# A change to a kernel

A Trainium2 kernel in raw Bass. Each change is traced through the code before it is run; then its result is given, and at the end why.

## The inputs

From the reference program:

~~~python
D_MODEL = 1024
BATCH = 1
SEQ = 1024
DEPTH = 1
D_MIX = D_MODEL
D_POOL = D_MIX // 2
D_CONV = D_MIX - D_POOL
POOL_WINDOWS = (2, 4, 8, 16)
N_POOL_GROUPS = len(POOL_WINDOWS)
POOL_GROUP = D_POOL // N_POOL_GROUPS
CONV_WIDTH = 31
N_CONV_HEADS = 4
CONV_HEAD = D_CONV // N_CONV_HEADS
D_IN = D_POOL + 2 * D_CONV
N_GROUPS = 4
EXPERTS_PER_GROUP = 8
N_EXPERTS = N_GROUPS * EXPERTS_PER_GROUP
TOP_K_FINE = 2
D_EXPERT = D_MODEL // 2
MOE_BLOCK = 128
D_PLE = 256
LN_EPS = 1e-5
DN_ALPHA = (2 * DEPTH) ** 0.25
DN_BETA = (8 * DEPTH) ** -0.25
kernel_name = "hybrid_pool_conv_hmoe_deepnorm"
_drawn_inputs = setup_inputs
def setup_inputs(seed: int = 0) -> dict:
    key = jax.random.key(seed)
    k = jax.random.split(key, 26)
    f32 = jnp.float32
    nrm = lambda kk, shape, s: jax.random.normal(kk, shape, f32) * s
    L = DEPTH
    return {
        "x": nrm(k[0], (BATCH, SEQ, D_MODEL), 1.0),
        "p": nrm(k[1], (DEPTH, BATCH, SEQ, D_PLE), 1.0),
        "w_in": nrm(k[2], (L, D_MODEL, D_IN), D_MODEL ** -0.5),
        "w_pool_mix": nrm(k[3], (L, N_POOL_GROUPS, POOL_GROUP, POOL_GROUP), POOL_GROUP ** -0.5),
        "pool_scale": 1.0 + nrm(k[4], (L, D_POOL), 0.1),
        "w_dw": nrm(k[5], (L, CONV_WIDTH, D_CONV), CONV_WIDTH ** -0.5),
        "b_dw": nrm(k[6], (L, D_CONV), 0.01),
        "conv_ln_g": 1.0 + nrm(k[7], (L, D_CONV), 0.05),
        "conv_ln_b": nrm(k[8], (L, D_CONV), 0.01),
        "w_out": nrm(k[9], (L, D_MIX, D_MODEL), D_MIX ** -0.5 * DN_BETA),
        "ln1_g": 1.0 + nrm(k[10], (L, D_MODEL), 0.05),
        "ln1_b": nrm(k[11], (L, D_MODEL), 0.01),
        "w_coarse": nrm(k[12], (L, D_MODEL, N_GROUPS), D_MODEL ** -0.5),
        "b_coarse": nrm(k[13], (L, N_GROUPS), 0.01),
        "w_fine": nrm(k[14], (L, D_MODEL, N_EXPERTS), D_MODEL ** -0.5),
        "b_fine": nrm(k[15], (L, N_EXPERTS), 0.01),
        "w_gate": nrm(k[16], (L, N_EXPERTS, D_MODEL, D_EXPERT), D_MODEL ** -0.5),
        "w_up": nrm(k[17], (L, N_EXPERTS, D_MODEL, D_EXPERT), D_MODEL ** -0.5),
        "w_down": nrm(k[18], (L, N_EXPERTS, D_EXPERT, D_MODEL), D_EXPERT ** -0.5 * DN_BETA),
        "ln2_g": 1.0 + nrm(k[19], (L, D_MODEL), 0.05),
        "ln2_b": nrm(k[20], (L, D_MODEL), 0.01),
        "w_ple_proj": nrm(k[21], (L, D_PLE, D_MODEL), D_PLE ** -0.5 * DN_BETA),
        "w_ple_gate": nrm(k[22], (L, D_MODEL, D_MODEL), D_MODEL ** -0.5),
        "ln3_g": 1.0 + nrm(k[23], (L, D_MODEL), 0.05),
        "ln3_b": nrm(k[24], (L, D_MODEL), 0.01),
    }
def setup_inputs(seed=0):
    import zlib
    import numpy as np
    out = dict(_drawn_inputs(seed))
    spreads = {}
    factors = {'b_dw': 8.0,
     'conv_ln_g': 3.51,
     'conv_ln_b': 23.682,
     'ln1_b': 4.179,
     'b_coarse': 25.034,
     'b_fine': 25.139,
     'ln2_b': 6.087,
     'ln3_b': 5.698}
    for name, (base, spread) in spreads.items():
        noise = np.random.default_rng([zlib.crc32(name.encode()), seed]).standard_normal(out[name].shape)
        drawn = base * np.exp(spread * noise) if base else spread * noise
        out[name] = __import__('jax').numpy.asarray(drawn.astype(out[name].dtype))
    for name, factor in factors.items():
        out[name] = (out[name] * factor).astype(out[name].dtype)
    return out
~~~

## The kernel

This version passes the check below. Parts that the changes do not touch are left out, as marked.

~~~python
import concourse.bass as bass
from concourse import mybir
from contextlib import ExitStack
P = 128
def build_block(nc, x, p, w_in, w_pool_mix, pool_scale, w_dw, b_dw, conv_ln_g, conv_ln_b, w_out,
                ln1_g, ln1_b, w_coarse, b_coarse, w_fine, b_fine, w_gate, w_up, w_down,
                ln2_g, ln2_b, w_ple_proj, w_ple_gate, ln3_g, ln3_b, out, *debug):
    f32, f32r, i32 = mybir.dt.float32, mybir.dt.float32r, mybir.dt.int32
    ALU, ACT, AX = mybir.AluOpType, mybir.ActivationFunctionType, mybir.AxisListType
    ADD, SUB, MUL = ALU.add, ALU.subtract, ALU.mult
    _, S, D = x.shape
    TT = S // P
    KC = D // P
    HALF = S // 2
    DEPTH = p.shape[0]
    DP = p.shape[3]
    KP = DP // P
    NPG = w_pool_mix.shape[1]
    DPOOL = NPG * P
    DCONV = w_dw.shape[2]
    HEADS = DCONV // P
    TAPS = w_dw.shape[1]
    WINDOWS = [2 << g for g in range(NPG)]
    NG = w_coarse.shape[2]
    NE = w_fine.shape[2]
    EG = NE // NG
    NR = NG + NE
    FE = w_gate.shape[3]
    KF = FE // P
    KH = KC // 2
    BT = 64
    MAXB = 64
    IN_FLIGHT = 3
    SLOTS = 3
    ROUND = NG * SLOTS
    NG_TURN = ROUND // NG
    ALPHA = float((2 * DEPTH) ** 0.25)
    EPS = 1e-5
    BIG = 8192.0
    NPRM = TAPS + 4
    PAD = TAPS - 1
    WPAD = 16
    ctx = ExitStack()
    with ctx:
        RING = 16512
        GU = KC * 2 * FE * 4
        WD = KF * D * 4
        SLOT = GU + WD
        FIX = RING + SLOTS * SLOT
        def at(name, shape, dt, offset):
            return nc.alloc_sbuf_tensor_at(name, shape, dt, offset=offset)
# ... lines 52 to 54 left out
        def fix(name, shape, dt=f32):
            size = 4
            for n in shape[1:]:
                size *= n
            a = at(name, shape, dt, top[0])
            top[0] += (size + 31) // 32 * 32
            return a
        xh = fix("xh", [P, TT, D])
# ... lines 63 to 65 left out
        before = fix("before", [P, P])
        prm = fix("prm", [P, HEADS, NPRM])
        wr = fix("wr", [P, KC, NR])
        rbias = fix("rbias", [P, NR])
        io64 = fix("io64", [P, MAXB])
        iolo = fix("iolo", [P, P])
        tokA = fix("tokA", [P, 2, TT])
        tokB = fix("tokB", [P, 2, TT])
        halfv = fix("halfv", [P, 1])
        thr = fix("thr", [P, S // BT])
        rev4 = fix("rev4", [P, NG])
        rev8 = fix("rev8", [P, EG])
        rcnt = fix("rcnt", [P, WPAD])
        epsv = fix("epsv", [P, 1])
# ... lines 80 to 86 stand in the diff
        sidx = fix("sidx", [P, 1], i32)
        SCR = top[0]
        SCR_END = 229368
        xTh = at("xTh", [P, KC, S], f32r, RING)
        xTl = at("xTl", [P, KC, S], f32r, RING + SLOT)
        mixT = at("mixT", [P, KC, S], f32, RING + 2 * SLOT)
        P0, P1, P2 = (RING + s * SLOT + GU for s in range(SLOTS))
        wch = [at(f"wch{j}", [P, KC, P], f32r, P0 + j * 4096) for j in range(3)]
        wcl = [at(f"wcl{j}", [P, KC, P], f32r, (P0 + 3 * 4096, P1, P1 + 4096)[j]) for j in range(3)]
        win2 = at("win2", [P, S], f32, P1 + 8192)
        win3 = at("win3", [P, S], f32, P1 + 12288)
        wcs = [at(f"wcs{j}", [P, KC, P], f32, P2 + j * 4096) for j in range(3)]
        yv = at("yv", [P, S], f32, FIX + 4 * 4096)
# ... lines 100 to 104 left out
        def scratch(name, shape, dt=f32):
            size = 4
            for n in shape[1:]:
                size *= n
            a = at(name, shape, dt, scr[0])
            scr[0] += (size + 31) // 32 * 32
            if scr[0] > SCR_END:
                raise ValueError(name)
            return a
# ... lines 114 to 130 left out
        hTt = scratch("hTt", [P, KC, P])
# ... lines 132 to 146 left out
        both = at("both", [P, TT, NE], f32, scr[0] - TT * NE * 4)
# ... lines 148 to 169 left out
        tpre = tiny("tpre", [P, TT + 1, NE])
        nbf = tiny("nbf", [P, NE])
        incl = tiny("incl", [P, NE])
        cmp16 = tiny("cmp16", [P, NE, S // BT])
# ... lines 174 to 194 stand in the diff
        pTh = [scratch(f"pTh{b}", [P, KP, P], f32r) for b in range(2)]
        pTl = [scratch(f"pTl{b}", [P, KP, P], f32r) for b in range(2)]
        turn3 = scratch("turn3", [P, 1])
        st2 = scratch("st2", [P, 2, 6])
        mv2 = scratch("mv2", [P, 2])
        st3 = scratch("st3", [P, 2, 6])
        mv3 = scratch("mv3", [P, 2])
        sd3 = scratch("sd3", [P, 2])
        ps = ctx.enter_context(nc.psum_tensor("ps", [P, 8, 512], f32))
        def bank(b, n=1):
            return ps[:, b, :] if n == 1 else ps[:, b:b + n, :].rearrange("q b n -> q (b n)")
        h_dram = nc.dram_tensor("h_dram", [2 * S, D // 2], f32, kind="Internal").ap()
        y_dram = nc.dram_tensor("y_dram", [4 * S, D // 2], f32, kind="Internal").ap()
        def sem(name):
            return ctx.enter_context(nc.semaphore(name))
# ... lines 210 to 257 left out
        ht_ready = sem("ht_ready")
        rt_done = sem("rt_done")
        lg_ready = sem("lg_ready")
# ... lines 261 to 276 left out
        part_in = [[sem(f"part_in{s}_{m}") for m in range(6)] for s in range(SLOTS)]
        gath = sem("gath")
        gidx_ready = sem("gidx_ready")
        sidx_ready = sem("sidx_ready")
        hbt_done = sem("hbt_done")
# ... lines 282 to 284 left out
        gact_ready = sem("gact_ready")
        at_done = sem("at_done")
        at_ready = sem("at_ready")
# ... lines 288 to 294 stand in the diff
        yp_in = [sem(f"yp_in{b}") for b in range(2)]
        pt_in = [sem(f"pt_in{b}") for b in range(2)]
        v2_ready = sem("v2_ready")
# ... lines 298 to 303 stand in the diff
        gate_done = sem("gate_done")
        ple_done = sem("ple_done")
        n3_ready = sem("n3_ready")
        m3_ready = sem("m3_ready")
        sig3_ready = sem("sig3_ready")
        z3_ready = sem("z3_ready")
# ... lines 310 to 314 left out
        def passes(dst, ah, al, bh, bl, first, last):
            nc.tensor.matmul(dst, ah, bh, start=first, stop=False)
# ... lines 317 to 330 left out
        def bc_row(v):
            return v.rearrange("a n -> (a n)").rearrange("(o n) -> o n", o=1).broadcast_to([P, v.shape[1]])
        @block.sync
        def _(sp):
            w_in_v = w_in[0].rearrange("(k q) n -> q k n", q=P)
            def chunk(j, i):
                sp.dma_start(wcs[j][:, :, :], w_in_v[:, :, bass.ds(chunk_col(j, i), P)]).then_inc(wc_in[j], 16)
            x_v = x[0].rearrange("(t q) d -> q t d", q=P)
            def load_x(c, done):
                sp.dma_start(xh[:, 2 * c:2 * c + 2, :], x_v[:, 2 * c:2 * c + 2, :]).then_inc(done, 16)
# ... lines 341 to 351 left out
            sp.wait_ge(wcl_ready[2], HEADS)
# ... lines 353 to 357 left out
            sp.dma_start(g1[:, :], bc_row(ln1_g)).then_inc(ln1_in, 16)
            sp.dma_start(b1[:, :], bc_row(ln1_b)).then_inc(ln1_in, 16)
            sp.dma_start(xh[:, 0:TT // 2, :], x_v[:, 0:TT // 2, :]).then_inc(x_again[0], 16)
# ... lines 361 to 363 left out
            def piece(v, s, m, turn=0):
                e, g = NG_TURN * turn + v // NG, v % NG
                if m < 4:
                    src = (wg_v, wu_v)[m % 2]
                    ks = slice(m // 2 * KH, (m // 2 + 1) * KH)
                    dst = gu_w[s][:, ks, m % 2, :]
                else:
                    src = wd_v
                    ks = slice((m - 4) * KF // 2, (m - 3) * KF // 2)
                    dst = wd_w[s][:, ks, :]
# ... lines 374 to 378 left out
            sp.wait_ge(conv_out, HEADS)
            sp.dma_start(xh[:, TT // 2:TT, :], x_v[:, TT // 2:TT, :]).then_inc(x_again[1], 16)
            h_rows = h_dram.rearrange("(t q c) n -> t q (c n)", q=P, c=2)
            def store_h(t, b, _):
                sp.wait_ge(h_ready, t + 1)
                sp.dma_start(h_rows[bass.ds(t, 1), :, :].rearrange("a q n -> (a q) n"), hb[b][:, :]).then_inc(h_stored[b], 16)
# ... lines 385 to 389 left out
            first = [(v, m) for v in range(SLOTS) for m in range(4)] + [(SLOTS - 1, 4), (SLOTS - 1, 5)]
# ... lines 391 to 397 left out
            def next_expert(v, turn):
                s, r = v % SLOTS, ROUND // SLOTS * turn + v // SLOTS
                sp_end = sp.value_load(bnd[0:1, bass.ds(ROUND * turn + v - (SLOTS - 1), 1)], min_val=1, max_val=MAXB)
                for m in range(6):
                    if m == 0:
                        sp.wait_ge(gu_done, sp_end)
                    if m == 4:
                        sp.wait_ge(down_done, sp_end)
# ... lines 406 to 409 left out
                    else:
                        sp.wait_ge(part_in[SLOTS - 1][m + 6 - IN_FLIGHT], 16 * r)
                    piece(v, s, m, turn)
            with sp.Fori(0, (NE - SLOTS) // ROUND) as turn:
                for v in range(SLOTS, SLOTS + ROUND):
# ... lines 415 to 429 stand in the diff
            out_rows = out.rearrange("a (t q) n -> (a t) q n", q=P)
            def load_tile(t, b):
# ... lines 432 to 439 stand in the diff
                    sp.wait_ge(yt_done, t + 1)
                    load_tile(t + 2, b)
                sp.wait_ge(o_ready, t + 1)
                sp.dma_start(out_rows[bass.ds(t, 1), :, :].rearrange("a q n -> (a q) n"), ob[b][:, :]).then_inc(o_stored[b], 16)
# ... lines 444 to 447 left out
        def _(pool):
            n_own = [0]
            def own(ins):
                n_own[0] += 1
                ins.then_inc(pool_own, 1)
                pool.wait_ge(pool_own, n_own[0])
# ... lines 454 to 460 left out
            pool.dma_start(wr[:, :, 0:NG], w_coarse[0].rearrange("(k q) n -> q k n", q=P)).then_inc(small_in, 16)
            pool.dma_start(wr[:, :, NG:NR], w_fine[0].rearrange("(k q) n -> q k n", q=P)).then_inc(small_in, 16)
            pool.dma_start(rbias[:, 0:NG], bc_row(b_coarse)).then_inc(small_in, 16)
            pool.dma_start(rbias[:, NG:NR], bc_row(b_fine)).then_inc(small_in, 16)
# ... lines 465 to 491 left out
            def windows(g):
                pool.wait_ge(up_ready, 2 * (g + 1))
                src, pad = upT, WPAD
# ... lines 495 to 500 left out
                while w < WINDOWS[g]:
                    dst = dsts[n % 2]
# ... lines 503 to 514 left out
                nc.gpsimd.tensor_tensor(pooled[:, :], cur_sum[:, 0:S], upT[:, WPAD:WPAD + S], SUB).then_inc(pooled_ready, 1)
# ... lines 516 to 523 left out
            for k in range(KC):
                pool.wait_ge(woh_ready, k + 1)
                nc.gpsimd.tensor_tensor(wol[:, k, :], wos[k % 2][:, :], woh[:, k, :].bitcast(f32), SUB).then_inc(wol_ready, 1)
# ... lines 527 to 533 left out
            def gather(n):
                nc.gpsimd.tensor_copy(gidx[:, :], gtab[:, bass.ds(n, 1)]).then_inc(gidx_ready, 1)
                pool.wait_ge(gidx_ready, n + 1)
                pool.reg_alu(bound, nil, 2 * S - 1, ADD)
                nc.gpsimd.indirect_dma_start(
                    out=hblk[:, :], out_offset=None, in_=h_dram,
                    in_offset=bass.IndirectOffsetOnAxis(ap=gidx[:, 0:1], axis=0),
                    bounds_check=bound, oob_is_err=False).then_inc(gath, 16)
            def scatter(n, first=False):
                if not first:
                    pool.wait_ge(scat, n * 16)
                nc.gpsimd.tensor_copy(sidx[:, :], stab[:, bass.ds(n, 1)]).then_inc(sidx_ready, 1)
                pool.wait_ge(sidx_ready, n + 1)
                pool.wait_ge(y_ready, n + 1)
                pool.reg_alu(bound, nil, 4 * S - 1, ADD)
                nc.gpsimd.indirect_dma_start(
                    out=y_dram, out_offset=bass.IndirectOffsetOnAxis(ap=sidx[:, 0:1], axis=0),
                    in_=yb[:, :], in_offset=None,
                    bounds_check=bound, oob_is_err=False).then_inc(scat, 16)
            pool.wait_ge(h_stored[0], 16 * TT // 2)
            pool.wait_ge(h_stored[1], 16 * TT // 2)
            gather(0)
# ... lines 556 to 565 stand in the diff
            def scale_shift(t, b, _):
                pool.wait_ge(n3_ready, t + 1)
                nc.gpsimd.tensor_tensor(ob[b][:, :], ob[b][:, :], g3[:, :], MUL).then_inc(m3_ready, 1)
                pool.wait_ge(m3_ready, t + 1)
                nc.gpsimd.tensor_tensor(ob[b][:, :], ob[b][:, :], b3[:, :], ADD).then_inc(o_ready, 1)
            pairs(pool, scale_shift)
        @block.scalar
        def _(act):
            CP = ACT.Copy
            def high(j, i):
                act.wait_ge(wc_in[j], 16 * (i + 1))
                nc.scalar.activation(wch[j][:, :, :], wcs[j][:, :, :], CP).then_inc(wch_ready[j], 1)
            for t in range(TT):
                act.wait_ge(xt_done, t + 1)
                nc.scalar.activation(xTh[:, :, t * P:(t + 1) * P],
                                     bank(4 + 2 * (t % 2), 2).rearrange("q (k m) -> q k m", k=KC), CP).then_inc(xh_ready, 1)
# ... lines 582 to 591 left out
            def pool_input(i, th):
# ... lines 593 to 595 left out
                nc.scalar.activation(upT[:, WPAD + th * HALF:WPAD + (th + 1) * HALF], bank(4 + th), CP).then_inc(up_ready, 1)
            def pool_output(i):
                for th in range(2):
                    act.wait_ge(mix_done, 2 * i + th + 1)
                    nc.scalar.activation(mixT[:, i, th * HALF:(th + 1) * HALF],
                                         bank(6 + th), CP, scale=prm[:, i, NPRM - 1:NPRM]).then_inc(mix_ready, 1)
            def head_square(i):
                act.wait_ge(dev_ready, i + 1)
                nc.scalar.activation(sqr[:, :, :].rearrange("q t m -> q (t m)"), yv[:, :], ACT.Square).then_inc(sq_ready, 1)
            def head_deviation(i):
                act.wait_ge(var_done, i + 1)
                nc.scalar.activation(csd[:, :], bank(6)[:, 0:TT], ACT.Sqrt, bias=epsv[:, :]).then_inc(csd_ready, 1)
            def head_swish(i):
                act.wait_ge(yn_ready, i + 1)
                nc.scalar.activation(mixT[:, i + NPG, :], yv[:, :], ACT.Silu,
                                     scale=cur[i % 2][:, TAPS + 1:TAPS + 2], bias=cur[i % 2][:, TAPS + 2:TAPS + 3]).then_inc(conv_out, 1)
# ... lines 612 to 618 left out
            for i in range(1, HEADS):
                gate_sigmoid(i)
                if i < HEADS - 1:
                    high(0, i + 1)
                    high(1, i + 1)
                pool_output(i - 1)
                head_square(i - 1)
                pool_input(i, 0)
                head_deviation(i - 1)
                pool_input(i, 1)
                if i < HEADS - 1:
                    high(2, i + 1)
                head_swish(i - 1)
            def w_out_high(k):
# ... lines 633 to 643 stand in the diff
            def evac_ht(t, b):
                act.wait_ge(ht_done, t + 1)
                nc.scalar.activation(hTt[:, :, :], bank(4, 2).rearrange("q (k m) -> q k m", k=KC), CP).then_inc(ht_ready, 1)
            act.wait_ge(conv_out, HEADS)
            act.wait_ge(mix_ready, 2 * NPG)
            split_mix(0, 0)
            def proj_tile(t, b, at_least):
                if at_least < TT - 1:
# ... lines 652 to 663 stand in the diff
            nc.scalar.activation(ce[:, :, :], cd[:, :, :], ACT.Exp).then_inc(ce_ready, 1)
            act.wait_ge(m2_ready, 1)
            nc.scalar.activation(ex[:, :], m2[:, :], ACT.Exp).then_inc(ex_ready, 1)
            act.wait_ge(tab_ready, 1)
            act_blocks = act.value_load(bnd[0:1, NE:NE + 1], min_val=NE, max_val=MAXB - 1)
            def act_block(n, first=False):
# ... lines 670 to 672 left out
                nc.scalar.activation(aT[:, :, :, :].rearrange("q c h m -> q (c h m)"), bank(2)[:, 0:FE // 2], CP).then_inc(at_ready, 1)
                act.wait_ge(down_done, n + 1)
                if not first:
                    act.wait_ge(scat, n * 16)
                nc.scalar.activation(yb[:, :], bank(3), CP).then_inc(y_ready, 1)
# ... lines 678 to 687 stand in the diff
                    if not first:
                        act.wait_ge(z3_ready, t)
                    nc.scalar.activation(sg3[:, c * 512:(c + 1) * 512], bank(3 + c), ACT.Sigmoid).then_inc(sig3_ready, 1)
                act.wait_ge(var3_ready, t + 1)
                nc.scalar.activation(sd3[:, 0:1], mv3[:, 1:2], ACT.Sqrt, bias=epsv[:, :]).then_inc(sd3_ready, 1)
# ... lines 693 to 698 stand in the diff
                if at_least >= 1:
                    finish_tile(t - 1, first=(at_least == 1))
            pairs(act, last_tile)
            finish_tile(TT - 1)
        @block.vector
        def _(dve):
            V = nc.vector
            n_own = [0]
            def own(ins):
                n_own[0] += 1
                ins.then_inc(dve_own, 1)
                dve.wait_ge(dve_own, n_own[0])
            for t in range(TT):
                dve.wait_ge(xh_ready, t + 1)
                cols = slice(t * P, (t + 1) * P)
                V.tensor_tensor(xTl[:, :, cols], bank(4 + 2 * (t % 2), 2).rearrange("q (k m) -> q k m", k=KC),
                                xTh[:, :, cols].bitcast(f32), SUB).then_inc(xl_ready, 1)
            dve.wait_ge(prm_done, 1)
            V.tensor_copy(prm[:, :, :].rearrange("q h n -> q (h n)"), bank(7)[:, 0:HEADS * NPRM]).then_inc(prm_ready, 1)
# ... lines 718 to 721 left out
            def deviation(i):
                dve.wait_ge(mean_done, 2 * (i + 1))
                V.tensor_tensor(yv[:, :], yv[:, :], bank(6, 2), SUB).then_inc(dev_ready, 1)
            def inverse(i):
# ... lines 726 to 728 left out
                V.tensor_tensor(diag[:, :, :], ident[:, :].unsqueeze(1).broadcast_to([P, TT, P]),
                                crs[:, :].unsqueeze(2).broadcast_to([P, TT, P]), MUL).then_inc(diag_ready, 1)
            def normalise(i):
                dve.wait_ge(inv_done, 2 * (i + 1))
                V.tensor_tensor(yv[:, :], yv[:, :], bank(6, 2), MUL).then_inc(yn_ready, 1)
            def conv_head(i):
# ... lines 735 to 739 left out
                for th in range(2):
# ... lines 741 to 743 left out
                    V.tensor_tensor(uT[:, PAD + th * HALF:PAD + (th + 1) * HALF], bank(th), sig1[:, cols], MUL).then_inc(u_ready, 1)
# ... lines 745 to 748 left out
                V.tensor_scalar(acc0[:, :], uT[:, 0:S], c[:, 0:1], c[:, TAPS:TAPS + 1], MUL, ADD).then_inc(conv_step, 1)
                V.tensor_scalar(acc1[:, :], uT[:, 1:1 + S], c[:, 1:2], None, MUL).then_inc(conv_step, 1)
                for j in range(2, TAPS):
# ... lines 752 to 759 left out
                    V.scalar_tensor_tensor(acc[:, :], uT[:, j:j + S], c[:, j:j + 1], acc[:, :], MUL, ADD).then_inc(conv_step, 1)
# ... lines 761 to 763 left out
                V.tensor_tensor(yv[:, :], acc0[:, :], acc1[:, :], ADD).then_inc(conv_ready, 1)
            NORM_AT = (6, 14, 22)
            for i in range(HEADS):
                conv_head(i)
            deviation(HEADS - 1)
            inverse(HEADS - 1)
            normalise(HEADS - 1)
# ... lines 771 to 779 stand in the diff
            for c in range(2):
                dve.wait_ge(x_again[c], 16)
            LN1 = 5
            def proj_tile(t, b, at_least):
                xt = xh[:, bass.ds(t, 1), :].rearrange("q a n -> q (a n)")
                if at_least >= 1:
                    dve.wait_ge(h_ready, t)
                if at_least < TT - 1:
                    if at_least >= 1:
# ... lines 789 to 791 left out
                V.scalar_tensor_tensor(vt1[:, :], xt, ALPHA, bank(2 * b, 2), MUL, ADD).then_inc(v1_ready, 1)
# ... lines 793 to 803 left out
                V.tensor_scalar(vt1[:, :], vt1[:, :], mv1[:, 0:1], sd1[:, 1:2], SUB, MUL).then_inc(ln1_own, 1)
                dve.wait_ge(ln1_own, n + 4)
                V.tensor_tensor(vt1[:, :], vt1[:, :], g1[:, :], MUL).then_inc(ln1_own, 1)
                dve.wait_ge(ln1_own, n + 5)
                if at_least >= 2:
                    dve.wait_ge(h_stored[b], (t - b) * 8)
# ... lines 810 to 819 stand in the diff
            def over(a, *shape):
                return a.broadcast_to([P, *shape])
            own(V.tensor_reduce(cm[:, :], coarse, op=ALU.max, axis=AX.X))
            V.tensor_tensor(cd[:, :, :], coarse, over(cm[:, :].unsqueeze(2), TT, NG), SUB).then_inc(cd_ready, 1)
            dve.wait_ge(cd_ready, 1)
            own(V.tensor_scalar(ohg[:, :, :], cd[:, :, :], 0.0, None, ALU.is_ge))
            own(V.tensor_tensor(ohg[:, :, :], ohg[:, :, :], over(rev4[:, :].unsqueeze(1), TT, NG), MUL))
            own(V.tensor_reduce(cm[:, :], ohg[:, :, :], op=ALU.max, axis=AX.X))
            own(V.tensor_tensor(ohg[:, :, :], over(rev4[:, :].unsqueeze(1), TT, NG), over(cm[:, :].unsqueeze(2), TT, NG), ALU.is_equal))
            own(V.tensor_tensor(gsel[:, :, :, :], fine, over(ohg[:, :, :].unsqueeze(3), TT, NG, EG), MUL))
            own(V.tensor_reduce(sel[:, :, :], gsel[:, :, :, :].rearrange("q t g e -> q t e g"), op=ADD, axis=AX.X))
            own(V.tensor_reduce(cm[:, :], sel[:, :, :], op=ALU.max, axis=AX.X))
            own(V.tensor_tensor(sel[:, :, :], sel[:, :, :], over(cm[:, :].unsqueeze(2), TT, EG), SUB))
# ... lines 833 to 846 left out
            V.tensor_tensor(both[:, :, :], onehot[:, 0, :, :, :].rearrange("q t e g -> q t (e g)"),
                            onehot[:, 1, :, :, :].rearrange("q t e g -> q t (e g)"), ADD).then_inc(oneh_ready, 1)
# ... lines 849 to 869 left out
            for k in range(2):
                own(V.tensor_tensor(onehot[:, k, :, :, :].rearrange("q t e g -> q t (e g)"),
                                    onehot[:, k, :, :, :].rearrange("q t e g -> q t (e g)"), base[:, :, :], MUL))
                own(V.tensor_reduce(posf[:, k * TT:(k + 1) * TT], onehot[:, k, :, :, :].rearrange("q t e g -> q t (e g)"),
                                    op=ADD, axis=AX.X))
# ... lines 875 to 877 left out
            own(V.scalar_tensor_tensor(posf[:, :], hif[:, :], -float(BT), posf[:, :], MUL, ADD))
# ... lines 879 to 881 left out
            own(V.tensor_tensor(ohlo[:, :, :], over(iolo[:, :].unsqueeze(1), 2 * TT, P), over(posf[:, :].unsqueeze(2), 2 * TT, P), ALU.is_equal))
            own(V.tensor_tensor(ohhi[:, :, :], over(io64[:, :].unsqueeze(1), 2 * TT, MAXB), over(hif[:, :].unsqueeze(2), 2 * TT, MAXB), ALU.is_equal))
            for c, tok in ((0, tokA), (1, tokB)):
# ... lines 885 to 891 stand in the diff
            def h_block(n):
                dve.wait_ge(hbt_done, n)
                V.tensor_copy(hTb[:, :, :, :].rearrange("q c h m -> q (c h m)"), bank(1)).then_inc(hbt_ready, 1)
            h_block(1)
            with dve.Fori(0, dve_blocks) as n:
# ... lines 897 to 906 stand in the diff
                dve.wait_ge(sig3_ready, 2 * (t + 1))
                dve.wait_ge(ple_done, t + 1)
                if at_least >= 1:
# ... lines 910 to 916 stand in the diff
                dve.wait_ge(ln3_own, n + 3)
                V.memset(turn3[:, :], 0.0)
                V.bn_aggr(mv3[:, :], st3[:, :, :].rearrange("q c s -> q (c s)")).then_inc(var3_ready, 1)
# ... lines 920 to 923 left out
                if at_least >= 2:
                    dve.wait_ge(o_stored[b], (t - b) * 8)
                V.tensor_scalar(ob[b][:, :], z3[:, :], mv3[:, 0:1], sd3[:, 0:1], SUB, MUL).then_inc(n3_ready, 1)
            def norm_tile(t, b, at_least):
# ... lines 928 to 933 stand in the diff
                dve.wait_ge(v2_ready, t + 1)
                for c in range(2):
                    V.bn_stats(st2[:, c, :], yt[b][:, c * 512:(c + 1) * 512]).then_inc(ln2_own, 1)
                dve.wait_ge(ln2_own, n + 3)
                V.memset(turn3[:, :], 0.0)
                V.bn_aggr(mv2[:, :], st2[:, :, :].rearrange("q c s -> q (c s)")).then_inc(var2_ready, 1)
                dve.wait_ge(sd2_ready, t + 1)
                dve.wait_ge(var2_ready, t + 1)
                V.reciprocal(sd3[:, 1:2], sd3[:, 1:2]).then_inc(ln2_own, 1)
                dve.wait_ge(ln2_own, n + 4)
                V.tensor_scalar(yt[b][:, :], yt[b][:, :], mv2[:, 0:1], sd3[:, 1:2], SUB, MUL).then_inc(ln2_own, 1)
                dve.wait_ge(ln2_own, n + 5)
                V.tensor_tensor(yt[b][:, :], yt[b][:, :], g2[:, :], MUL).then_inc(y2_own, 1)
                dve.wait_ge(y2_own, t + 1)
                V.tensor_tensor(yt[b][:, :], yt[b][:, :], b2[:, :], ADD).then_inc(y2_ready, 1)
            norm_tile(0, 0, 0)
            def last_tile(t, b, at_least):
                dve.wait_ge(yth_ready, t + 1)
                V.tensor_tensor(pTl[b][:, :, :], bank(2)[:, 0:DP].rearrange("q (k m) -> q k m", k=KP),
# ... lines 953 to 962 stand in the diff
        def _(pe):
            T = nc.tensor
            pe.wait_ge(ident_ready, 1)
            def x_tile(t):
# ... lines 967 to 970 left out
                for k in range(KC):
                    ins = T.transpose(ps[:, 4 + 2 * (t % 2) + k // 4, (k % 4) * P:(k % 4 + 1) * P], xh[:, t, k * P:(k + 1) * P], ident[:, :])
                ins.then_inc(xt_done, 1)
            def z_chunk(j, i, first=False, halves=(0, 1)):
# ... lines 975 to 980 left out
                for th in halves:
                    cols = slice(th * HALF, (th + 1) * HALF)
                    for k in range(KC):
                        ins = passes(bank(2 * j + th), wch[j][:, k, :], wcl[j][:, k, :], xTh[:, k, cols], xTl[:, k, cols], k == 0, k == KC - 1)
                    ins.then_inc(z_done[j], 1)
            def pool_mix(g):
# ... lines 987 to 990 left out
                for th in range(2):
                    T.matmul(bank(6 + th), wmix[:, g, :], pooled[:, th * HALF:(th + 1) * HALF], start=True, stop=True).then_inc(mix_done, 1)
            def head_mean(i):
                pe.wait_ge(mix_ready, 2 * (i + 1))
                pe.wait_ge(conv_ready, i + 1)
                for th in range(2):
                    T.matmul(bank(6 + th), meanw[:, :], yv[:, th * HALF:(th + 1) * HALF], start=True, stop=True).then_inc(mean_done, 1)
            def head_variance(i):
                pe.wait_ge(sq_ready, i + 1)
                for t in range(TT):
                    ins = T.matmul(bank(6)[:, t:t + 1], sqr[:, t, :], meanw[:, 0:1], start=True, stop=True)
                ins.then_inc(var_done, 1)
# ... lines 1003 to 1018 left out
            for h in range(HEADS):
                ins = T.transpose(bank(7)[:, h * NPRM:(h + 1) * NPRM], rows[:, h * P:(h + 1) * P], ident[0:NPRM, 0:NPRM])
            ins.then_inc(prm_done, 1)
# ... lines 1022 to 1034 left out
            pool_mix(HEADS - 1)
            head_mean(HEADS - 1)
            head_variance(HEADS - 1)
            head_inverse(HEADS - 1)
            pe.wait_ge(wol_ready, KC)
            pe.wait_ge(small_in, 80)
            def route(t, b):
                pe.wait_ge(h_ready, t + 1)
# ... lines 1043 to 1070 stand in the diff
            T.matmul(bank(1)[:, 0:TT * NE], ones[:, :], M, start=True, stop=True).then_inc(rank_done, 1)
            pe.wait_ge(oh_ready, 2)
            for a in range(2 * TT):
                ins = T.matmul(bank(0)[:, 0:2 * MAXB], ohlo[:, a, :], ohab[:, a, :, :].rearrange("q c n -> q (c n)"),
                               start=(a == 0), stop=(a == 2 * TT - 1))
            ins.then_inc(tab_done, 1)
            pe.wait_ge(tab_ready, 1)
            def h_block(n):
                pe.wait_ge(gath, 16 * n)
                for c in range(KC // 2):
                    ins = T.transpose(bank(1)[:, c * P:(c + 1) * P], hblk[:, c * P:(c + 1) * P], ident[:, :])
                ins.then_inc(hbt_done, 1)
            def expert_block(n, s, r):
                pe.wait_ge(hbt_ready, n + 1)
                for k in range(KC):
# ... lines 1086 to 1088 left out
                    for j in range(2):
                        ins = T.matmul(ps[j * BT:(j + 1) * BT, 0, :].rearrange("q (c n) -> q c n", c=2),
                                       hTb[:, k % KH, k // KH, :], gu_w[s][:, k, :, j * (FE // 2):(j + 1) * (FE // 2)],
                                       start=(k == 0), stop=(k == KC - 1))
                ins.then_inc(gu_done, 1)
                h_block(n + 2)
                pe.wait_ge(gact_ready, n + 1)
                for c in range(KF // 2):
                    ins = T.transpose(bank(2)[:, c * P:(c + 1) * P], gact[:, c * P:(c + 1) * P], ident[:, :])
                ins.then_inc(at_done, 1)
                pe.wait_ge(at_ready, n + 1)
                for k in range(KF):
                    if k % (KF // 2) == 0:
                        pe.wait_ge(part_in[s][4 + k // (KF // 2)], 16 * (r + 1))
                    for j in range(2):
                        ins = T.matmul(ps[j * BT:(j + 1) * BT, 3, :], aT[:, k % (KF // 2), k // (KF // 2), :],
                                       wd_w[s][:, k, j * (D // 2):(j + 1) * (D // 2)],
                                       start=(k == 0), stop=(k == KF - 1))
                ins.then_inc(down_done, 1)
            h_block(1)
            def expert(e, s, r):
                lo = pe.value_load(bnd[0:1, bass.ds(e, 1)], min_val=0, max_val=MAXB)
                hi = pe.value_load(bnd[0:1, bass.ds(e + 1, 1)], min_val=1, max_val=MAXB)
# ... lines 1112 to 1118 left out
            pe.wait_ge(wgl_ready, KC + KP)
            def turn(t, b, at_least):
                pe.wait_ge(pt_in[b], (t - b) * 8 + 16)
                pe.wait_ge(y2_ready, t + 1)
# ... lines 1123 to 1126 left out
                for k in range(KC):
                    ins = T.transpose(ps[:, k // 4, (k % 4) * P:(k % 4 + 1) * P], yt[b][:, k * P:(k + 1) * P], ident[:, :])
                ins.then_inc(yt_done, 1)
            def gate(t, b, at_least):
                pe.wait_ge(ytl_ready, t + 1)
                for c in range(2):
# ... lines 1133 to 1135 left out
                    for k in range(KC):
                        ins = passes(bank(3 + c), yTh[b][:, k, :], yTl[b][:, k, :], wgh[:, k, cols], wgl[:, k, cols], k == 0, k == KC - 1)
# ... lines 1138 to 1140 left out
                for c in range(2):
                    cols = slice(c * 512, (c + 1) * 512)
                    for k in range(KP):
                        ins = passes(bank(5 + c), pTh[b][:, k, :], pTl[b][:, k, :], wph[:, k, cols], wpl[:, k, cols], k == 0, k == KP - 1)
                ins.then_inc(ple_done, 1)
            def last_tile(t, b, at_least):
                turn(t, b, at_least)
                if at_least >= 1:
                    gate(t - 1, 1 - b, at_least - 1)
# ... lines 1150 to 1170 left out
~~~

## The check

Each version is built for the chip and then run in the instruction-level simulator with its race detector on. The run must end, and the outputs must be finite and agree with the reference within bounds. A version can fail by a data race, a semaphore race, a deadlock, NaN or inf, wrong values, a read of memory that it has not written, or a refusal by the build. The simulator fills memory that was never written with NaN and refuses most reads of bytes that still belong to an earlier tile.

## Change 1, to the kernel above

~~~diff
--- before.py
+++ after.py
@@ -80,7 +80,7 @@
         onev = fix("onev", [P, NE])
         lg = fix("lg", [P, TT, NR])
         wts = fix("wts", [P, 2, TT])
-        gtab = fix("gtab", [P, MAXB], i32)
+        gtab = fix("gtab", [P, MAXB + 1], i32)
         stab = fix("stab", [P, MAXB], i32)
         bnd = fix("bnd", [P, NE + 1], i32)
         gidx = fix("gidx", [P, 1], i32)
@@ -174,21 +174,22 @@
         posf = tiny("posf", [P, 2 * TT])
         posi = tiny("posi", [P, 2 * TT], i32)
         hif = tiny("hif", [P, 2 * TT])
+        wgr = at("wgr", [P, KC, D], f32, RING + 2 * SLOT)
+        wpr = at("wpr", [P, KP, D], f32, RING + 2 * SLOT + GU)
+        wgl = at("wgl", [P, KC, D], f32r, RING + 2 * SLOT)
+        wpl = at("wpl", [P, KP, D], f32r, RING + 2 * SLOT + GU)
+        wph = at("wph", [P, KP, D], f32r, RING + 2 * SLOT + GU + KP * D * 4)
         wgh = at("wgh", [P, KC, D], f32r, RING)
-        wgl = at("wgl", [P, KC, D], f32r, RING + 32768)
-        wph = at("wph", [P, KP, D], f32r, RING + 65536)
-        wpl = at("wpl", [P, KP, D], f32r, RING + 73728)
-        wgs = [at(f"wgs{b}", [P, D], f32, RING + 81920 + b * 4096) for b in range(2)]
-        yp = [at(f"yp{b}", [P, 2, D], f32, RING + 90112 + b * 8192) for b in range(2)]
-        yt = [at(f"yt{b}", [P, D], f32, RING + 106496 + b * 4096) for b in range(2)]
-        yTh = [at(f"yTh{b}", [P, KC, P], f32r, RING + 114688 + b * 4096) for b in range(2)]
-        yTl = [at(f"yTl{b}", [P, KC, P], f32r, RING + 122880 + b * 4096) for b in range(2)]
-        sg3 = at("sg3", [P, D], f32, RING + 131072)
-        z3 = at("z3", [P, D], f32, RING + 135168)
-        ob = [at(f"ob{b}", [P, D], f32, RING + 139264 + b * 4096) for b in range(2)]
+        yp = [at(f"yp{b}", [P, 2, D], f32, RING + GU + b * 8192) for b in range(2)]
+        yt = [at(f"yt{b}", [P, D], f32, RING + SLOT + b * 4096) for b in range(2)]
+        yTh = [at(f"yTh{b}", [P, KC, P], f32r, RING + SLOT + 8192 + b * 4096) for b in range(2)]
+        yTl = [at(f"yTl{b}", [P, KC, P], f32r, RING + SLOT + 16384 + b * 4096) for b in range(2)]
+        sg3 = at("sg3", [P, D], f32, RING + SLOT + 24576)
+        z3 = at("z3", [P, D], f32, RING + SLOT + 28672)
+        ob = [at(f"ob{b}", [P, D], f32, RING + SLOT + 32768 + b * 4096) for b in range(2)]
+        g2 = at("g2", [P, D], f32, RING + SLOT + 40960)
+        b2 = at("b2", [P, D], f32, RING + SLOT + 45056)
         scr[0] = SCR
-        g2 = scratch("g2", [P, D])
-        b2 = scratch("b2", [P, D])
         g3 = scratch("g3", [P, D])
         b3 = scratch("b3", [P, D])
         pt = [scratch(f"pt{b}", [P, DP]) for b in range(2)]
@@ -288,7 +289,7 @@
         down_done = sem("down_done")
         y_ready = sem("y_ready")
         scat = sem("scat")
-        wgs_in = [sem(f"wgs_in{b}") for b in range(2)]
+        ple_in = sem("ple_in")
         wgh_ready = sem("wgh_ready")
         wgl_ready = sem("wgl_ready")
         ln23_in = sem("ln23_in")
@@ -298,6 +299,7 @@
         var2_ready = sem("var2_ready")
         sd2_ready = sem("sd2_ready")
         y2_ready = sem("y2_ready")
+        y_kept = sem("y_kept")
         yt_done = sem("yt_done")
         yth_ready = sem("yth_ready")
         ytl_ready = sem("ytl_ready")
@@ -415,15 +417,14 @@
                     next_expert(v, turn)
             for v in range(SLOTS + (NE - SLOTS) // ROUND * ROUND, NE):
                 next_expert(v, 0)
+            last2 = (NE - 1) // SLOTS * SLOTS - 1
+            sp_end = sp.value_load(bnd[0:1, last2 + 1:last2 + 2], min_val=1, max_val=MAXB - 1)
+            sp.wait_ge(down_done, sp_end)
+            sp.dma_start(wgr[:, :, :], w_ple_gate[0].rearrange("(k q) n -> q k n", q=P)).then_inc(ple_in, 16)
+            sp.dma_start(wpr[:, :, :], w_ple_proj[0].rearrange("(k q) n -> q k n", q=P)).then_inc(ple_in, 16)
             sp_all = sp.value_load(bnd[0:1, NE:NE + 1], min_val=NE, max_val=MAXB - 1)
             sp.wait_ge(down_done, sp_all)
-            for k in range(KC + KP):
-                if k >= 2:
-                    sp.wait_ge(wgl_ready, k - 1)
-                src = w_ple_gate[0, k * P:(k + 1) * P, :] if k < KC else w_ple_proj[0, (k - KC) * P:(k - KC + 1) * P, :]
-                sp.dma_start(wgs[k % 2][:, :], src).then_inc(wgs_in[k % 2], 16)
-            sp.wait_ge(scat, sp_all * 16)
-            for v, dst in ((ln2_g, g2), (ln2_b, b2), (ln3_g, g3), (ln3_b, b3)):
+            for v, dst in ((ln2_g, g2), (ln2_b, b2)):
                 sp.dma_start(dst[:, :], bc_row(v)).then_inc(ln23_in, 16)
             y_rows = y_dram.rearrange("(t q c) n -> t q (c n)", q=P, c=4)
             p_rows = p[0].rearrange("a (t q) n -> (a t) q n", q=P)
@@ -432,8 +433,12 @@
                 sp.dma_start(yp[b][:, :, :].rearrange("q c n -> q (c n)"),
                              y_rows[bass.ds(t, 1), :, :].rearrange("a q n -> (a q) n")).then_inc(yp_in[b], 16)
                 sp.dma_start(pt[b][:, :], p_rows[bass.ds(t, 1), :, :].rearrange("a q n -> (a q) n")).then_inc(pt_in[b], 16)
+            sp.wait_ge(scat, sp_all * 16)
             load_tile(0, 0)
             load_tile(1, 1)
+            sp.wait_ge(gath, sp_all * 16 + 32)
+            for v, dst in ((ln3_g, g3), (ln3_b, b3)):
+                sp.dma_start(dst[:, :], bc_row(v)).then_inc(ln23_in, 16)
             def last(t, b, at_least):
                 if at_least < TT - 2:
                     sp.wait_ge(v2_ready, t + 1)
@@ -556,10 +561,12 @@
             n_blocks = pool.value_load(bnd[0:1, NE:NE + 1], min_val=NE, max_val=MAXB - 1)
             pool.wait_ge(hbt_done, 1)
             gather(1)
+            pool.wait_ge(hbt_done, 2)
+            gather(2)
             scatter(0, first=True)
             with pool.Fori(1, n_blocks) as n:
-                pool.wait_ge(hbt_done, n + 1)
-                gather(n + 1)
+                pool.wait_ge(hbt_done, n + 2)
+                gather(n + 2)
                 scatter(n)
             pool.wait_ge(scat, n_blocks * 16)
             pool.wait_ge(ln23_in, 64)
@@ -633,11 +640,16 @@
                 act.wait_ge(wos_in[k % 2], 16 * (k // 2 + 1))
                 nc.scalar.activation(woh[:, k, :], wos[k % 2][:, :], CP).then_inc(woh_ready, 1)
             act.wait_ge(z_done[2], 2 * HEADS)
-            for k in range(KC):
+            w_out_high(0)
+            w_out_high(1)
+            pool_output(HEADS - 1)
+            w_out_high(2)
+            w_out_high(3)
+            head_square(HEADS - 1)
+            w_out_high(4)
+            head_deviation(HEADS - 1)
+            for k in range(5, KC):
                 w_out_high(k)
-            pool_output(HEADS - 1)
-            head_square(HEADS - 1)
-            head_deviation(HEADS - 1)
             head_swish(HEADS - 1)
             def split_mix(t, b):
                 nc.scalar.activation(mh[b][:, :, :], mixT[:, :, tile_cols(t)], CP).then_inc(mh_ready, 1)
@@ -652,12 +664,12 @@
                     if at_least >= 1:
                         act.wait_ge(op_done, t)
                     split_mix(t + 1, 1 - b)
+                if at_least >= 1:
+                    evac_ht(t - 1, 1 - b)
                 act.wait_ge(var1_ready, t + 1)
                 nc.scalar.activation(sd1[:, 0:1], mv1[:, 1:2], ACT.Sqrt, bias=epsv[:, :]).then_inc(sd1_ready, 1)
                 act.wait_ge(h_ready, t + 1)
                 nc.scalar.activation(xh[:, bass.ds(t, 1), :].rearrange("q a n -> q (a n)"), hb[b][:, :], CP, scale=ALPHA).then_inc(h_kept, 1)
-                if at_least >= 1:
-                    evac_ht(t - 1, 1 - b)
             pairs(act, proj_tile)
             evac_ht(TT - 1, 1)
             act.wait_ge(cd_ready, 1)
@@ -678,10 +690,12 @@
             act_block(0, first=True)
             with act.Fori(1, act_blocks) as n:
                 act_block(n)
-            for k in range(KC + KP):
-                act.wait_ge(wgs_in[k % 2], 16 * (k // 2 + 1))
-                dst = wgh[:, k, :] if k < KC else wph[:, k - KC, :]
-                nc.scalar.activation(dst, wgs[k % 2][:, :], CP).then_inc(wgh_ready, 1)
+            act.wait_ge(ple_in, 32)
+            act.wait_ge(down_done, act_blocks)
+            for k in range(KP):
+                nc.scalar.activation(wph[:, k, :], wpr[:, k, :], CP).then_inc(wgh_ready, 1)
+            for k in range(KC):
+                nc.scalar.activation(wgh[:, k, :], wgr[:, k, :], CP).then_inc(wgh_ready, 1)
             def finish_tile(t, first=False):
                 for c in range(2):
                     act.wait_ge(gate_done, 2 * t + c + 1)
@@ -693,6 +707,8 @@
             def last_tile(t, b, at_least):
                 act.wait_ge(var2_ready, t + 1)
                 nc.scalar.activation(sd3[:, 1:2], mv2[:, 1:2], ACT.Sqrt, bias=epsv[:, :]).then_inc(sd2_ready, 1)
+                act.wait_ge(y2_ready, t + 1)
+                nc.scalar.activation(xh[:, bass.ds(t, 1), :].rearrange("q a n -> q (a n)"), yt[b][:, :], CP, scale=ALPHA).then_inc(y_kept, 1)
                 act.wait_ge(yt_done, t + 1)
                 nc.scalar.activation(pTh[b][:, :, :], bank(2)[:, 0:DP].rearrange("q (k m) -> q k m", k=KP), CP)
                 nc.scalar.activation(yTh[b][:, :, :], bank(0, 2).rearrange("q (k m) -> q k m", k=KC), CP).then_inc(yth_ready, 1)
@@ -771,9 +787,9 @@
             def split_mix(t, b):
                 dve.wait_ge(mh_ready, t + 1)
                 V.tensor_tensor(ml[b][:, :, :], mixT[:, :, tile_cols(t)], mh[b][:, :, :].bitcast(f32), SUB).then_inc(ml_ready, 1)
-            def logits(t):
+            def logits(t, b):
                 dve.wait_ge(rt_done, t + 1)
-                V.tensor_tensor(lg[:, bass.ds(t, 1), :].rearrange("q a n -> q (a n)"), bank(6)[:, 0:NR], rbias[:, :], ADD).then_inc(lg_ready, 1)
+                V.tensor_tensor(lg[:, bass.ds(t, 1), :].rearrange("q a n -> q (a n)"), bank(6 + b)[:, 0:NR], rbias[:, :], ADD).then_inc(lg_ready, 1)
             dve.wait_ge(ln1_in, 32)
             dve.wait_ge(small_in, 80)
             split_mix(0, 0)
@@ -810,10 +826,11 @@
                     dve.wait_ge(h_kept, t - 1)
                     dve.wait_ge(ht_done, t - 1)
                 V.tensor_tensor(hb[b][:, :], vt1[:, :], b1[:, :], ADD).then_inc(h_ready, 1)
-                if at_least >= 1:
-                    logits(t - 1)
+                if at_least >= 2:
+                    logits(t - 2, b)
             pairs(dve, proj_tile)
-            logits(TT - 1)
+            logits(TT - 2, 0)
+            logits(TT - 1, 1)
             dve.wait_ge(lg_ready, TT)
             coarse = lg[:, :, 0:NG]
             fine = lg[:, :, NG:NR].rearrange("q t (g e) -> q t g e", g=NG)
@@ -885,7 +902,8 @@
                 V.tensor_tensor(ohab[:, :, c, :], ohhi[:, :, :],
                                 over(tok[:, :, :].rearrange("q k t -> q (k t)").unsqueeze(2), 2 * TT, MAXB), MUL).then_inc(oh_ready, 1)
             dve.wait_ge(tab_done, 1)
-            own(V.tensor_scalar(gtab[:, :], bank(0)[:, 0:MAXB], halfv[:, :], None, ADD))
+            own(V.memset(gtab[:, MAXB:MAXB + 1], int(BIG)))
+            own(V.tensor_scalar(gtab[:, 0:MAXB], bank(0)[:, 0:MAXB], halfv[:, :], None, ADD))
             V.tensor_scalar(stab[:, :], bank(0)[:, MAXB:2 * MAXB], halfv[:, :], None, ADD).then_inc(tab_ready, 1)
             dve.wait_ge(tab_ready, 1)
             dve_blocks = dve.value_load(bnd[0:1, NE:NE + 1], min_val=NE, max_val=MAXB - 1)
@@ -897,10 +915,13 @@
                 dve.wait_ge(silu_ready, n + 1)
                 V.tensor_tensor(gact[:, :], sg[:, :], bank(0)[:, FE // 2:FE], MUL).then_inc(gact_ready, 1)
                 h_block(n + 2)
-            for k in range(KC + KP):
+            for k in range(KP + KC):
                 dve.wait_ge(wgh_ready, k + 1)
-                hi, lo = (wgh[:, k, :], wgl[:, k, :]) if k < KC else (wph[:, k - KC, :], wpl[:, k - KC, :])
-                V.tensor_tensor(lo, wgs[k % 2][:, :], hi.bitcast(f32), SUB).then_inc(wgl_ready, 1)
+                if k < KP:
+                    whole, hi, lo = wpr[:, k, :], wph[:, k, :], wpl[:, k, :]
+                else:
+                    whole, hi, lo = wgr[:, k - KP, :], wgh[:, k - KP, :], wgl[:, k - KP, :]
+                V.tensor_tensor(lo, whole, hi.bitcast(f32), SUB).then_inc(wgl_ready, 1)
             dve.wait_ge(ln23_in, 64)
             def finish_tile(t, b, at_least):
                 n = t * 4
@@ -910,7 +931,8 @@
                     dve.wait_ge(n3_ready, t)
                 V.tensor_tensor(z3[:, :], sg3[:, :], bank(5, 2), MUL).then_inc(ln3_own, 1)
                 dve.wait_ge(ln3_own, n + 1)
-                V.scalar_tensor_tensor(z3[:, :], yt[b][:, :], ALPHA, z3[:, :], MUL, ADD).then_inc(z3_ready, 1)
+                dve.wait_ge(y_kept, t + 1)
+                V.tensor_tensor(z3[:, :], xh[:, bass.ds(t, 1), :].rearrange("q a n -> q (a n)"), z3[:, :], ADD).then_inc(z3_ready, 1)
                 dve.wait_ge(z3_ready, t + 1)
                 for c in range(2):
                     V.bn_stats(st3[:, c, :], z3[:, c * 512:(c + 1) * 512]).then_inc(ln3_own, 1)
@@ -928,6 +950,9 @@
                 n = t * 5
                 xt = xh[:, bass.ds(t, 1), :].rearrange("q a n -> q (a n)")
                 dve.wait_ge(yp_in[b], (t - b) * 8 + 16)
+                if at_least >= 2:
+                    dve.wait_ge(y_kept, t - 1)
+                    dve.wait_ge(yt_done, t - 1)
                 V.scalar_tensor_tensor(xt, yp[b][:, 0, :], wts[:, 0, bass.ds(t, 1)], xt, MUL, ADD).then_inc(ln2_own, 1)
                 dve.wait_ge(ln2_own, n + 1)
                 V.scalar_tensor_tensor(yt[b][:, :], yp[b][:, 1, :], wts[:, 1, bass.ds(t, 1)], xt, MUL, ADD).then_inc(v2_ready, 1)
@@ -953,10 +978,10 @@
                                 pTh[b][:, :, :].bitcast(f32), SUB)
                 V.tensor_tensor(yTl[b][:, :, :], bank(0, 2).rearrange("q (k m) -> q k m", k=KC),
                                 yTh[b][:, :, :].bitcast(f32), SUB).then_inc(ytl_ready, 1)
+                if at_least < TT - 1:
+                    norm_tile(t + 1, 1 - b, at_least + 1)
                 if at_least >= 1:
                     finish_tile(t - 1, 1 - b, at_least - 1)
-                if at_least < TT - 1:
-                    norm_tile(t + 1, 1 - b, at_least + 1)
             pairs(dve, last_tile)
             finish_tile(TT - 1, 1, TT - 1)
         @block.tensor
@@ -1043,28 +1068,28 @@
                 for k in range(KC):
                     ins = T.transpose(ps[:, 4 + k // 4, (k % 4) * P:(k % 4 + 1) * P], hb[b][:, k * P:(k + 1) * P], ident[:, :])
                 ins.then_inc(ht_done, 1)
-            def route_mm(t, b, first):
+            def route_mm(t, b):
                 pe.wait_ge(ht_ready, t + 1)
-                if not first:
-                    pe.wait_ge(lg_ready, t)
                 for k in range(KC):
-                    ins = T.matmul(bank(6)[:, 0:NR], hTt[:, k, :], wr[:, k, :], start=(k == 0), stop=(k == KC - 1))
+                    ins = T.matmul(bank(6 + b)[:, 0:NR], hTt[:, k, :], wr[:, k, :], start=(k == 0), stop=(k == KC - 1))
                 ins.then_inc(rt_done, 1)
             def proj_tile(t, b, at_least):
                 pe.wait_ge(ml_ready, t + 1)
                 if at_least >= 2:
                     pe.wait_ge(v1_ready, t - 1)
                 for c in range(2):
+                    if c and at_least >= 2:
+                        route_mm(t - 2, b)
                     for k in range(KC):
                         ins = passes(bank(2 * b + c), mh[b][:, k, :], ml[b][:, k, :], woh[:, k, c * 512:(c + 1) * 512],
                                      wol[:, k, c * 512:(c + 1) * 512], k == 0, k == KC - 1)
                 ins.then_inc(op_done, 1)
                 if at_least >= 1:
                     route(t - 1, 1 - b)
-                    route_mm(t - 1, 1 - b, at_least == 1)
             pairs(pe, proj_tile)
+            route_mm(TT - 2, 0)
             route(TT - 1, 1)
-            route_mm(TT - 1, 1, False)
+            route_mm(TT - 1, 1)
             pe.wait_ge(oneh_ready, 1)
             M = both[:, :, :].rearrange("q t e -> q (t e)")
             T.matmul(bank(0)[:, 0:TT * NE], before[:, :], M, start=True, stop=True)
~~~

### Trace

1. The diff, hunk by hunk.
 - `gtab` grows to MAXB+1.
 - Last-phase layout: `wgr`/`wgl` share slot 2's GU, `wpr`/`wpl`/`wph` take slot 2's WD, `wgh` takes slot 0's GU and `yp` its WD. `yt`, `yTh`, `yTl`, `sg3`, `z3`, `ob`, `g2`, `b2` take slot 1. `g3` moves to SCR.
 - Semaphores: `ple_in` replaces `wgs_in`; `y_kept` is new.
 - SP: early `wgr`/`wpr` loads; `g2`/`b2`, tiles, then `g3`/`b3` after `gath`.
 - Pool: one extra gather in advance.
 - ACT: `w_out_high` interleaved; `evac_ht` earlier; the ple split; `y_kept` copy into `xh`.
 - DVE: `logits` lags two tiles and uses bank 6+b; `gtab` memset; the ple lows; `z3` reads `xh`; `norm_tile` guards; `norm_tile(t + 1)` goes ahead of `finish_tile(t - 1)`.
 - PE: `route_mm` delayed and on bank 6+b.

2. Space. GU = 8*2*512*4 = 32768, WD = 16384, SLOT = 49152. `wgr` is 32768, `wpr` plus `wph` 16384: exactly slot 2. Slot 1 use: yt 8192, yTh 8192, yTl 8192, sg3 and z3 8192, ob 8192, g2 and b2 8192, ending at 49152. `yp` 16384 fills slot 0's WD. `gtab` goes from 256 to 288 padded bytes, moving SCR by 32. The scratch total cannot be formed from the printed lines; the last phase loses 8192 there.

3. Is slot 2 free when `wgr` arrives? `last2` = 31//3*3-1 = 29, slot 29%3 = 2; experts 30 and 31 use slots 0 and 1. `sp.wait_ge(down_done, sp_end)` with bnd[30] covers every block of expert 29, and PE had waited on its `part_in`. ACT writes `wph` and `wgh` after `ple_in` 32 and `down_done` for all blocks. DVE writes `wgl` in place elementwise over `wgr` after `wgh_ready`, so ACT has already read each chunk. Closed.

4. Gathers. Indices 0, 1, 2, then n+2 for n = 1..nb-1, so the last is nb+1 and `gath` ends at 16*nb+32, the value SP waits for. With nb = 63 the index is 64, inside the 65 columns, set to 8192 by the memset; the bound 2047 skips it. gather(n+2) waits `hbt_done` n+2; PE's expert_block(n) raises it in h_block(n+2), whose own need is gather n+1, issued a trip earlier. Last: nb+1, raised by h_block(nb+1). No cycle; `gidx` and `hblk` are reused only after the previous gather landed.

5. Could `g3`/`b3` land on a live expert buffer? The removed SP loop waited `wgl_ready`, which put SP behind DVE's trailing `h_block(nb + 1)` copy into `hTb`. The new waits `scat` and `gath` do not imply that copy. Whether `hTb` lies in SCR..SCR+8192 is decided in left-out lines, so this stays a possibility only.

6. Projection phase. Single `hTt`: evac_ht(t-1) waits `ht_done` t, raised by route(t-1), which follows route_mm(t-2) on PE; the Trainium skill's TensorE page says matmuls complete in program order, so the reader is done. Banks 4 and 5: route(t-1) follows the `ht_ready` t-1 wait inside route_mm(t-2), for t >= 2. Bank 6+b at t = 4: route_mm(2) writes bank 6, last read by logits(0) in DVE's trip 2; PE waited `ml_ready` 5, which DVE raises in trip 3 after that read. Tail: route_mm(6,0), route(7), route_mm(7,1) meet logits 6 and 7. Closed.

7. `w_out_high` order. Calls 0 and 1, output, 2 and 3, square, 4, deviation, 5 to 7, swish: each index once, ascending. The old order ran all eight before `pool_output`, so the new one asks for less ahead of it. The matching SP reload lines are not printed.

8. `y_kept`. ACT copies ALPHA*yt into `xh` tile t after `y2_ready` t+1, and DVE's `z3` add waits `y_kept` t+1. norm_tile(2) rewrites yt[0] after `y_kept` 1 and `yt_done` 1. The factor ALPHA is applied once. Data order holds.

9. Does swapping `norm_tile` and `finish_tile` on DVE agree with ACT's order? ACT's last_tile(t) raises `sd2_ready` for tile t first, and ends with `finish_tile(t - 1, ...)`. That contains `act.wait_ge(var3_ready, t + 1)`, which for the call on tile t-1 asks for `var3_ready` t. Only DVE's finish_tile(t-1) raises it, at the `bn_aggr` into `mv3`.

10. First trips. DVE before the loop: norm_tile(0) waits `sd2_ready` 1, given by ACT last_tile(0). DVE last_tile(0): norm_tile(1) waits `sd2_ready` 2. ACT last_tile(0) has no finish, goes to last_tile(1), receives `var2_ready` 2 and raises `sd2_ready` 2. Good so far; DVE finishes norm_tile(1), and ACT, with `y2_ready` 2 and `yt_done` 2, splits tile 1.

11. Trip t = 1. DVE after `ytl_ready` calls norm_tile(2, ...). It gets `yp_in`, raises `var2_ready` 3, then stops at `dve.wait_ge(sd2_ready, t + 1)`, value 3. ACT, still in last_tile(1), runs finish_tile(0): both sigmoids go through on `gate_done` 1 and 2, then it stops at `var3_ready` 1. The third `sd2_ready` increment sits in ACT's last_tile(2), after this wait. `var3_ready` 1 sits in DVE's finish_tile(0), after norm_tile(2).

12. Can anything else free the pair? `sd2_ready` is raised only in ACT's last_tile and `var3_ready` only in DVE's finish_tile in the printed code. Semaphore waits hold each queue in its order; the architecture page gives each engine its own stream, synchronised only by semaphores. The old DVE order ran finish_tile(0) before norm_tile(2), matching ACT; the swap left ACT unchanged. The cycle closes on every schedule.

13. Weighing. The `hTb` overlap of step 5 is possible and hangs on unseen addresses. The ACT/DVE cycle of step 11 is certain, independent of data and timing. The forecast is that the run stops at tile 1 of the last phase with both engines waiting on each other.

Verdict before the run: it deadlocks (chance of passing: 3 in 100).

### Result

The version failed with a data race.

~~~text
PsumBankConflict: PSUM bank conflict (core 0): PE WRITE(ps) and the earlier DVE READ(ps) both use PSUM bank 6, partitions 0-31, and nothing orders them: the earlier instruction is DVE instruction #242 and engine PE is only synchronized with DVE instructions through #241.
Prior Instruction I-2232 : DVE TensorTensor wait:S[rt_done]>=5 out=[dt.float32@lg_74_set+144:[[288, 128], [1, 36]]] in=[dt.float32@ps_set+3072:[[4096, 128], [1, 36]], dt.float32@rbias_62_set:[[36, 128], [1, 36]]] op=AluOpType.add  update:S[lg_ready]++1
Current Instruction I-3960 :  PE Matmult wait:S[ht_ready]>=7 out=[dt.float32@ps_set+3072:[[4096, 128], [1, 36]]] in=[dt.float32@wr_61_set:[[288, 128], [1, 36]], dt.float32@hTt_121_set:[[1024, 128], [1, 128]]] start_tensor_calc=True stop_tensor_calc=False tile_size=(128, 128) tile_position=(0, 0) 
~~~

## Trying a fix

PE I-3960 writes bank 6 after `ht_ready` 7: route_mm(6). DVE #242, waiting `rt_done` 5, is logits(4), reading that bank; PE knows DVE through #241. The change removed `pe.wait_ge(lg_ready, t)`. Inside the loop, trip t's `ml_ready` t+1 follows logits(t-4). The tail lacks that: `ml_ready` 8 and `h_ready` 7 precede logits(4) in DVE's trip 6. Equally `h_ready` 8 precedes logits(5), while route_mm(7) writes bank 7. Step 6 missed both. The repair needs `lg_ready` TT-3 and TT-2 there; loop calls need none. Separately, steps 9 to 12 hold: DVE's norm_tile(2) wants `sd2_ready` 3 while ACT's finish_tile(0) wants `var3_ready` 1. Moving ACT's next root ahead of its finish keeps the new DVE order.

~~~diff
--- before.py
+++ after.py
@@ -705,7 +705,9 @@
                 act.wait_ge(var3_ready, t + 1)
                 nc.scalar.activation(sd3[:, 0:1], mv3[:, 1:2], ACT.Sqrt, bias=epsv[:, :]).then_inc(sd3_ready, 1)
-            def last_tile(t, b, at_least):
+            def norm_root(t):
                 act.wait_ge(var2_ready, t + 1)
                 nc.scalar.activation(sd3[:, 1:2], mv2[:, 1:2], ACT.Sqrt, bias=epsv[:, :]).then_inc(sd2_ready, 1)
+            norm_root(0)
+            def last_tile(t, b, at_least):
                 act.wait_ge(y2_ready, t + 1)
                 nc.scalar.activation(xh[:, bass.ds(t, 1), :].rearrange("q a n -> q (a n)"), yt[b][:, :], CP, scale=ALPHA).then_inc(y_kept, 1)
@@ -713,4 +715,6 @@
                 nc.scalar.activation(pTh[b][:, :, :], bank(2)[:, 0:DP].rearrange("q (k m) -> q k m", k=KP), CP)
                 nc.scalar.activation(yTh[b][:, :, :], bank(0, 2).rearrange("q (k m) -> q k m", k=KC), CP).then_inc(yth_ready, 1)
+                if at_least < TT - 1:
+                    norm_root(t + 1)
                 if at_least >= 1:
                     finish_tile(t - 1, first=(at_least == 1))
@@ -1088,6 +1092,8 @@
                     route(t - 1, 1 - b)
             pairs(pe, proj_tile)
+            pe.wait_ge(lg_ready, TT - 3)
             route_mm(TT - 2, 0)
             route(TT - 1, 1)
+            pe.wait_ge(lg_ready, TT - 2)
             route_mm(TT - 1, 1)
             pe.wait_ge(oneh_ready, 1)
~~~

`lg_ready` 5 and 6 come from logits(4) and logits(5), whose matmuls PE has already issued, so both waits end and order the banks. ACT now raises `sd2_ready` t+2 before finish_tile(t-1), matching DVE; eight roots remain, one before the loop and seven inside. Remaining risks are the unprinted PE guards on banks 3 to 6, which may lean on the old DVE order, and the unprinted place of `hTb` against `g3`, `b3` or `pt`. These outweigh any doubt over the edits. Chance of passing: 72 in 100.

The patched version failed with a data race.

~~~text
RaceCondition: Single-core race (core 0)
WRITE(g3_177) without proper synchronization with prior op WRITE(hTb_128) which is DVE instruction #409, but this WRITE is only synchronized with DVE instructions through #408. The current op is SDMA packets on HWDGE queue of SP (qSPDynamicHW) engines 0,1,2,3,4,5,6,7,8,9,10,11,12,13,14,15 (#236 on engine 0).
Prior Instruction I-2410 : DVE TensorCopy wait:S[hbt_done]>=R[DVE_tmp_2407] out=[dt.float32@hTb_128_set:[[512, 128], [1, 512]]] in=[dt.float32@ps_set+512:[[4096, 128], [1, 512]]]  update:S[hbt_ready]++1
Current Instruction I-941 :  SP DMACopy wait:S[gath]>=R[SP_tmp_938] out=[dt.float32@g3_177_set:[[1024, 128], [1, 1024]]] in=[dt.float32@in_ln3_g_dram_set:[[0, 128], [1, 1024]]] queue=qSPDynamicHW mode=Copy oob_is_err=True cce_op=AluOpType.bypass single_packet=False ant_dge_precooked=True  update:S[ln23_in]+=16
~~~

### A second try, on top of the first

The bank race is gone, and a fault it hid shows; whether the lockstep cure holds is not yet seen, since no `ln3_g` load had completed. SP's write of `g3` overlaps `hTb`, written by DVE #409 after `hbt_done`; SP is synchronized with DVE only through #408. That copy is the trailing h_block(nb + 1), nb the block count. `gath` reaches 16*nb+32 after `hbt_done` nb+1, so it covers PE's reads of `hblk`, not the copy after them. `down_done` and `scat` do not wait for it either. The removed `wgl_ready` waits covered it, as step 5 suspected. Its completion is `hbt_ready` nb+1: one copy before the loop, nb inside. SP must wait for that before `g3` and `b3`; the earlier `pt` loads drew no message.

~~~diff
--- before.py
+++ after.py
@@ -438,4 +438,5 @@
             load_tile(1, 1)
             sp.wait_ge(gath, sp_all * 16 + 32)
+            sp.wait_ge(hbt_ready, sp_all + 1)
             for v, dst in ((ln3_g, g3), (ln3_b, b3)):
                 sp.dma_start(dst[:, :], bc_row(v)).then_inc(ln23_in, 16)
~~~

DVE raises `hbt_ready` exactly nb+1 times, and none of those copies depends on SP's last loads, so the wait ends and orders `g3` and `b3` after the trailing `hTb` write. No later increment exists. The last phase now runs for the first time: the moved root order was traced without a cycle, but unprinted PE guards for banks 3 to 6 and other scratch tenants under `b3` could still fail. These risks are moderate. Chance of passing: 79 in 100.

The patched version passed the check.

The pass confirms the set of cures: both `lg_ready` waits, the moved root and the `hbt_ready` wait; no hunk was tested alone, and the patched version was not run on a chip. Each wait names the access it protects. The early `norm_tile` and the third advance gather stay; what is given up is overlap of the `g3` and `b3` loads with DVE's trailing `hTb` copy. Try 1's worry about PE guards, like try 2's about other tenants of `b3`, was a guess at left-out lines.

## Why change 1 failed

The deciding rule is that two engines' accesses to one PSUM bank and quadrant must be ordered. The Trainium skill's PSUM page says that hardware does not arbitrate and a real overlap raises `PSUM_COLLISION`. The removed `pe.wait_ge(lg_ready, t)` gave that order to every tile after the first. The transposes and ACT's copy in between make an overlap improbable on a chip.

The second race follows another rule: a DMA may overwrite a buffer only once its issuer has waited, directly or through a chain, for another engine's last access to it, a write that nobody reads included. Before the change SP's staging loop waited `wgl_ready` up to 8, which DVE raises only after its block loop.

The ACT and DVE cycle follows a third rule: two engines that wait on each other must take the shared steps in compatible orders. The old DVE order, finish before norm, gave that.

The trace in hindsight. Step 6 went wrong at its end: "Tail: route_mm(6,0), route(7), route_mm(7,1) meet logits 6 and 7. Closed." It matched each tail matmul with its own consumer and never asked who last read the bank. The t = 4 check was right, but its cover, `ml_ready`, does not reach the tail, where no `proj_tile` runs. Step 1 also left out the removed `pe.wait_ge(lg_ready, t)`, the line to trace.

Step 5 was right to suspect the removed `wgl_ready` waits; try 1 left that point open, and its run showed that `hTb` does lie under `g3`.

The cycle of steps 9 to 12 follows from the printed lines, but no run showed it: the bank conflict stopped the run first, and the patched version lacks the cycle because `norm_root(t + 1)` precedes `finish_tile` on ACT. Step 13 forecast a stop in the last phase because step 6 had closed the tail, so the earlier conflict was not weighed at all.

To carry over. When a change removes a wait that protected a PSUM bank and lets alternating banks and lagged calls replace it, check each call after the loop against the bank's last reader, as the loop's own waits may not reach there. Ask of every removed wait what else it ordered, a trailing write that nobody reads included.
